# A change to a kernel

A Trainium2 kernel in Tile. Each change is traced through the code before it is run; then its result is given, and at the end why.

## The inputs

From the reference program:

~~~python
D_MODEL = 1024
BATCH = 1
SEQ = 256
DEPTH = 2
H_A = 8
D_A = 64
H_I = 4
D_I = 64
TOPK_MAX = 256
H_B = 4
D_B = 64
D_FF = 2816
CONV_W = 3
PLE_DIM = 256
ROPE_THETA = 10000.0
Q_BLOCK = 128
EPS = 1e-6
W_A = H_A * D_A
W_B = H_B * 2 * D_B
N_IN = W_A + D_A + D_A + H_I * D_I + D_I + H_I + 2 * (H_B * 2 * D_B) + W_B + 2 * D_MODEL
kernel_name = 'hybrid_dsa_diffattn_convffn_ple'
_drawn_inputs = setup_inputs
def setup_inputs(seed: int = 0) -> dict:
    key = jax.random.key(seed)
    ks = jax.random.split(key, 24)
    f32 = jnp.float32
    def nrm(k, shape, scale):
        return jax.random.normal(k, shape, f32) * scale
    def gain(k, shape):
        return 1.0 + 0.05 * jax.random.normal(k, shape, f32)
    return {
        'x': nrm(ks[0], (BATCH, SEQ, D_MODEL), 1.0),
        'p': nrm(ks[1], (DEPTH, BATCH, SEQ, PLE_DIM), 1.0),
        'g_mix_norm': gain(ks[2], (DEPTH, D_MODEL)),
        'w_in': nrm(ks[3], (DEPTH, D_MODEL, N_IN), D_MODEL ** -0.5),
        'g_qa': gain(ks[4], (DEPTH, D_A)),
        'g_ka': gain(ks[5], (DEPTH, D_A)),
        'g_qb': gain(ks[6], (DEPTH, D_B)),
        'g_kb': gain(ks[7], (DEPTH, D_B)),
        'lam_q1': nrm(ks[8], (DEPTH, D_B), 0.1),
        'lam_k1': nrm(ks[9], (DEPTH, D_B), 0.1),
        'lam_q2': nrm(ks[10], (DEPTH, D_B), 0.1),
        'lam_k2': nrm(ks[11], (DEPTH, D_B), 0.1),
        'g_subln': gain(ks[12], (DEPTH, 2 * D_B)),
        'w_branch_a': nrm(ks[13], (DEPTH, W_A, D_MODEL), W_A ** -0.5),
        'w_branch_b': nrm(ks[14], (DEPTH, W_B, D_MODEL), W_B ** -0.5),
        'w_out': nrm(ks[15], (DEPTH, D_MODEL, D_MODEL), D_MODEL ** -0.5),
        'g_ffn_norm': gain(ks[16], (DEPTH, D_MODEL)),
        'w_up': nrm(ks[17], (DEPTH, D_MODEL, 2 * D_FF), D_MODEL ** -0.5),
        'conv_w': nrm(ks[18], (DEPTH, CONV_W, 2 * D_FF), CONV_W ** -0.5),
        'conv_b': nrm(ks[19], (DEPTH, 2 * D_FF), 0.02),
        'w_down': nrm(ks[20], (DEPTH, D_FF, D_MODEL), D_FF ** -0.5),
        'g_ple_norm': gain(ks[21], (DEPTH, D_MODEL)),
        'w_ple_gate': nrm(ks[22], (DEPTH, D_MODEL, D_MODEL), D_MODEL ** -0.5),
        'w_ple_proj': nrm(ks[23], (DEPTH, PLE_DIM, D_MODEL), PLE_DIM ** -0.5),
    }
def setup_inputs(seed=0):
    import zlib
    import numpy as np
    out = dict(_drawn_inputs(seed))
    spreads = {}
    factors = {'g_qa': 6.04,
     'g_ka': 5.461,
     'lam_q1': 3.551,
     'lam_k2': 3.165,
     'conv_b': 2.766,
     'g_ple_norm': 4.495}
    for name, (base, spread) in spreads.items():
        noise = np.random.default_rng([zlib.crc32(name.encode()), seed]).standard_normal(out[name].shape)
        drawn = base * np.exp(spread * noise) if base else spread * noise
        out[name] = __import__('jax').numpy.asarray(drawn.astype(out[name].dtype))
    for name, factor in factors.items():
        out[name] = (out[name] * factor).astype(out[name].dtype)
    return out
~~~

## The kernel

This version passes the check below.

~~~python
import math
from contextlib import ExitStack
import concourse.bass as bass
import concourse.tile as tile
from concourse import mybir
from concourse.masks import make_identity
from concourse._compat import with_exitstack
F32 = mybir.dt.float32
F32R = mybir.dt.float32r
AF = mybir.ActivationFunctionType
ALU = mybir.AluOpType
AX = mybir.AxisListType
PSUM = bass.MemoryType.PSUM
P = 128
L = 256
D = 1024
DEPTH = 2
DFF = 2816
NF = DFF // P
KD = D // P
TOPK = 64
EPS = 1e-6
NEG = -1.0e30
SENT = -3.0e38
SENT_T = -2.0e38
C_IDX, C_QA, C_QB, C_KB, C_VB, C_G, C_BR, C_OUT, C_UP, C_DN, C_PG, C_PP = (
    0, 2, 4, 6, 8, 10, 18, 22, 26, 48, 59, 63)
NCHUNK = 64
N_IDX = 452
PREFETCH = 3
@with_exitstack
def decoder_kernel(ctx: ExitStack, tc: tile.TileContext, x, pT, ws, fc, tb, rope, out):
    nc = tc.nc
    const = ctx.enter_context(tc.tile_pool(name="const", bufs=1))
    wpool = ctx.enter_context(tc.tile_pool(name="wpool", bufs=1))
    blk = ctx.enter_context(tc.tile_pool(name="blk", bufs=8))
    sm = ctx.enter_context(tc.tile_pool(name="sm", bufs=2))
    T2 = dict(tag="t2", bufs=10)
    F4 = dict(tag="f4", bufs=3)
    ps_acc = ctx.enter_context(tc.tile_pool(name="ps_acc", bufs=4, space=PSUM))
    ps_tp = ctx.enter_context(tc.tile_pool(name="ps_tp", bufs=4, space=PSUM))
    h = const.tile([P, 2, D], F32, name="h")
    for i in range(2):
        nc.sync.dma_start(h[:, i, :], x[i * P:(i + 1) * P, :])
    nload = [0]
    ready = {}
    def load(idx):
        l, c = divmod(idx, NCHUNK)
        raw = wpool.tile([P, 2048], F32, name="raw", bufs=2)
        nc.sync.dma_start(raw, ws[l, c])
        wh = wpool.tile([P, 2048], F32R, name="wh", bufs=4)
        wl = wpool.tile([P, 2048], F32R, name="wl", bufs=4)
        nc.scalar.activation(wh, raw, AF.Copy)
        nc.vector.tensor_sub(wl, raw, wh.bitcast(F32))
        ready[idx] = (wh, wl)
    def chunk(l, c):
        idx = l * NCHUNK + c
        while nload[0] < min(idx + PREFETCH, DEPTH * NCHUNK):
            load(nload[0])
            nload[0] += 1
        return ready.pop(idx)
    fcs = []
    for l in range(DEPTH):
        f = const.tile([P, 201], F32, name=f"fc{l}")
        nc.scalar.dma_start(f, fc[l])
        fcs.append(f)
    rp = const.tile([P, 2, 2, 64], F32, name="rp")
    nc.scalar.dma_start(rp, rope)
    ident = const.tile([P, P], F32, name="ident")
    make_identity(nc, ident)
    cm = const.tile([P, L], F32, name="cm")
    nc.gpsimd.memset(cm, 0.0)
    nc.gpsimd.affine_select(out=cm[:, P:], in_=cm[:, P:], compare_op=ALU.is_ge, fill=NEG, base=0,
                            pattern=[[-1, P]], channel_multiplier=1)
    mhalf = const.tile([P, 8], F32, name="mhalf")
    nc.gpsimd.memset(mhalf, -0.5)
    def rpow(dst, src, mul, add):
        n = src.shape[1]
        t = sm.tile([P, 8], F32, name="pw", bufs=4)
        nc.gpsimd.tensor_scalar(t[:, :n], src, mul, add, op0=ALU.mult, op1=ALU.add)
        nc.gpsimd.tensor_tensor(dst, t[:, :n], mhalf[:, :n], op=ALU.pow)
    def row_rstd():
        rs = sm.tile([P, 2], F32, name="rstd", bufs=2)
        for i in range(2):
            ss = sm.tile([P, 1], F32, name="ss", bufs=2)
            junk = sm.tile([P, D], F32, name="junk", **F4)
            nc.scalar.activation(junk, h[:, i, :], AF.Square, accum_out=ss)
            rpow(rs[:, i:i + 1], ss, 1.0 / D, EPS)
        return rs
    def split_T(srcs, nk, scale, hi, lo):
        for k0 in range(0, nk, 2):
            pt = ps_tp.tile([P, 2, L], F32, name="tp")
            for j in range(2):
                for i in range(2):
                    nc.tensor.transpose(pt[:, j, i * P:(i + 1) * P],
                                        srcs[i][:, (k0 + j) * P:(k0 + j + 1) * P], ident)
            s = scale(k0)
            if s is None or isinstance(s, float):
                s = 1.0 if s is None else s
                nc.scalar.activation(hi[:, k0:k0 + 2, :], pt, AF.Copy, scale=s)
                nc.vector.scalar_tensor_tensor(lo[:, k0:k0 + 2, :], pt, s, hi[:, k0:k0 + 2, :].bitcast(F32),
                                               op0=ALU.mult, op1=ALU.subtract)
            else:
                for j in range(2):
                    s = scale(k0 + j)
                    nc.scalar.activation(hi[:, k0 + j, :], pt[:, j, :], AF.Copy, scale=s)
                    nc.vector.scalar_tensor_tensor(lo[:, k0 + j, :], pt[:, j, :], s,
                                                   hi[:, k0 + j, :].bitcast(F32),
                                                   op0=ALU.mult, op1=ALU.subtract)
    def hl(name):
        return (blk.tile([P, 8, L], F32R, tag="blk", name=name + "h"),
                blk.tile([P, 8, L], F32R, tag="blk", name=name + "l"))
    def gemm_a(xh, xl, ks, weights, n, evict):
        acc = [ps_acc.tile([P, 512], F32, name="acc") for _ in range(2)]
        for q, k in enumerate(ks):
            wh, wl = weights(q)
            for i in range(2):
                a, b = xh[:, k, i * P:(i + 1) * P], xl[:, k, i * P:(i + 1) * P]
                o = acc[i][:, :n]
                nc.tensor.matmul(o, a, wh, start=q == 0, stop=False)
                nc.tensor.matmul(o, a, wl, start=False, stop=False)
                nc.tensor.matmul(o, b, wh, start=False, stop=q == len(ks) - 1)
        for i in range(2):
            evict(i, acc[i])
    def stream(l, c0, n=512, per=4):
        cur = {}
        def w(q):
            c, r = divmod(q, per)
            if c not in cur:
                cur.clear()
                cur[c] = chunk(l, c0 + c)
            wh, wl = cur[c]
            return wh[:, r * 512:r * 512 + n], wl[:, r * 512:r * 512 + n]
        return w
    for l in range(DEPTH):
        lam_init = 0.8 - 0.6 * math.exp(-0.3 * l)
        f = fcs[l]
        t = sm.tile([P, 512], F32, name="tbl", **T2)
        nc.scalar.dma_start(t, tb[l])
        g_mix, g_ffn, g_ple = f[:, 0:8], f[:, 8:16], f[:, 16:24]
        cw = f[:, 24:200].rearrange("p (f c) -> p f c", c=4)
        gsub = sm.tile([P, 1], F32, name="gsub")
        nc.vector.tensor_scalar(gsub, f[:, 200:201], 1.0 - lam_init, None, op0=ALU.mult)
        lm = sm.tile([P, 4], F32, name="lm")
        lj = sm.tile([P, 2, 64], F32, name="lj")
        lv = t[:, 256:512].rearrange("p (a b) -> p a b", b=64)
        nc.vector.tensor_mul(lj, lv[:, 0:2, :], lv[:, 2:4, :])
        nc.vector.reduce_sum(lm[:, 0:2], lj, axis=AX.X)
        nc.scalar.activation(lm[:, 2:4], lm[:, 0:2], AF.Exp)
        nlam = sm.tile([P, 1], F32, name="nlam")
        nc.vector.tensor_sub(nlam, lm[:, 3:4], lm[:, 2:3])
        nc.vector.tensor_scalar(nlam, nlam, -lam_init, None, op0=ALU.add)
        rt = {}
        for gi, nm in enumerate(("qa", "ka", "qb", "kb")):
            tabs = sm.tile([P, 2, 2, 64], F32, name=f"rt_{nm}", bufs=1)
            g = t[:, gi * 64:(gi + 1) * 64]
            for i in range(2):
                nc.vector.tensor_mul(tabs[:, i, 0, :], rp[:, i, 0, :], g)
                for a, b in ((0, 32), (32, 0)):
                    nc.vector.tensor_mul(tabs[:, i, 1, a:a + 32], rp[:, i, 1, a:a + 32], g[:, b:b + 32])
            rt[nm] = tabs
        rt["i"] = rp
        rs = row_rstd()
        uh, ul = hl("u")
        split_T([h[:, 0, :], h[:, 1, :]], KD, lambda k: g_mix[:, k:k + 1], uh, ul)
        rsh = sm.tile([P, 2], F32, name="rsh")
        nc.vector.tensor_scalar(rsh, rs, 0.5, None, op0=ALU.mult)
        def project(c0, n, name):
            pr = [sm.tile([P, 512], F32, name=f"pr{name}", **T2) for _ in range(2)]
            def ev(i, acc):
                nc.scalar.activation(pr[i][:, :n], acc[:, :n], AF.Copy, scale=rs[:, i:i + 1])
            gemm_a(uh, ul, range(KD), stream(l, c0, n), n, ev)
            return pr
        def rope_rows(dst, src, n, tabs, i, dup=False):
            m1 = sm.tile([P, 8, 64], F32, name="m1", **T2)[:, :n, :]
            m2 = sm.tile([P, 8, 64], F32, name="m2", **T2)[:, :n, :]
            tA = tabs[:, i, 0, :].unsqueeze(1)
            nc.vector.tensor_mul(m1, src, tA.broadcast_to([P, n, 64]))
            for a, b in ((0, 32), (32, 0)):
                tB = tabs[:, i, 1, a:a + 32].unsqueeze(1)
                nc.vector.tensor_mul(m2[:, :, a:a + 32], src[:, :, b:b + 32], tB.broadcast_to([P, n, 32]))
            if dup:
                nc.vector.tensor_add(dst, m1.broadcast_to([P, 2, 64]), m2.broadcast_to([P, 2, 64]))
            else:
                nc.vector.tensor_add(dst, m1, m2)
        def head_ss(src, n):
            sq = sm.tile([P, 8, 64], F32, name="sq", **T2)[:, :n, :]
            ss = sm.tile([P, 8], F32, name="hss", bufs=3)
            nc.scalar.activation(sq, src, AF.Square)
            nc.vector.reduce_sum(ss[:, :n], sq, axis=AX.X)
            return ss[:, :n]
        def transposed(srcs, nb, dst):
            for b0 in range(0, nb, 2):
                n = min(2, nb - b0)
                pt = ps_tp.tile([P, 2, L], F32, name="tp")
                for j in range(n):
                    for i in range(2):
                        nc.tensor.transpose(pt[:, j, i * P:(i + 1) * P],
                                            srcs[i][:, (b0 + j) * P:(b0 + j + 1) * P], ident)
                nc.scalar.activation(dst[:, b0:b0 + n, :], pt[:, :n, :], AF.Copy)
        pi = project(C_IDX, N_IDX, "i")
        kk = []
        iq = []
        for i in range(2):
            v = pi[i]
            kki = sm.tile([P, 4, 64], F32, name="kk")
            rope_rows(kki[:, 0:2, :], v[:, 0:64].unsqueeze(1), 1, rt["ka"], i, dup=True)
            rope_rows(kki[:, 2:4, :], v[:, 384:448].unsqueeze(1), 1, rt["i"], i, dup=True)
            rk = sm.tile([P, 1], F32, name="rk")
            rpow(rk, head_ss(v[:, 0:64].unsqueeze(1), 1), 1.0 / 64, EPS)
            nc.vector.tensor_scalar(kki[:, 0:2, :], kki[:, 0:2, :], rk, None, op0=ALU.mult)
            kk.append(kki.rearrange("p a b -> p (a b)"))
            iqi = sm.tile([P, 4, 64], F32, name="iq")
            rope_rows(iqi, v[:, 128:384].rearrange("p (a b) -> p a b", b=64), 4, rt["i"], i)
            iq.append(iqi.rearrange("p a b -> p (a b)"))
        kT = sm.tile([P, 2, L], F32, name="kT", bufs=1)
        transposed(kk, 2, kT)
        iqT = sm.tile([P, 2, L], F32, name="iqT", **T2)
        transposed(iq, 2, iqT)
        mask = []
        for i in range(2):
            S = P * (i + 1)
            cmi = cm[:, 256 - S:]
            rel = sm.tile([P, 4, L], F32, name="rel", **F4)[:, :, :S]
            for r in range(2):
                ps = ps_tp.tile([P, 2, L], F32, name="tp")
                for b in range(2):
                    nc.tensor.matmul(ps[:, b, :S], iqT[r * 64:(r + 1) * 64, b, i * P:(i + 1) * P],
                                     kT[r * 64:(r + 1) * 64, 1, :S], start=True, stop=True)
                nc.scalar.activation(rel[:, r:4:2, :], ps[:, :, :S], AF.Relu)
            wv = sm.tile([P, 4], F32, name="wv")
            nc.vector.tensor_scalar(wv, pi[i][:, 448:452], 0.0625, None, op0=ALU.mult)
            sc = sm.tile([P, L], F32, name="sc")[:, :S]
            nc.vector.scalar_tensor_tensor(sc, rel[:, 0, :], wv[:, 0:1], cmi, op0=ALU.mult, op1=ALU.add)
            for hh in range(1, 4):
                nc.vector.scalar_tensor_tensor(sc, rel[:, hh, :], wv[:, hh:hh + 1], sc,
                                               op0=ALU.mult, op1=ALU.add)
            m8 = sm.tile([P, 8], F32, name="m8")
            for _ in range(TOPK // 8):
                nc.vector.max(m8, sc)
                nc.vector.match_replace(sc, m8, sc, SENT)
            mk = sm.tile([P, L], F32, name=f"mk{i}", bufs=1)[:, :S]
            nc.vector.tensor_scalar(mk, sc, SENT_T, NEG, op0=ALU.is_gt, op1=ALU.mult)
            if i == 0:
                nc.vector.tensor_add(mk, mk, cmi)
            mask.append(mk)
        def maps(qT, kTf, i, mk, rq, post):
            S = P * (i + 1)
            mx = sm.tile([P, 2, 4], F32, name="mx")
            nb = sm.tile([P, 2, 4], F32, name="nb")
            sums = sm.tile([P, 2, 4], F32, name="sums")
            rqv = rq.rearrange("p (b r) -> p r b", r=2)
            pe = blk.tile([P, 8, L], F32, tag="blk", name="pe")[:, :, :S]
            for hq in range(2):
                lgs = []
                for r in range(2):
                    ps = ps_tp.tile([P, 2, L], F32, name="tp")
                    for m in range(2):
                        b = 2 * hq + m
                        nc.tensor.matmul(ps[:, m, :S], qT[r * 64:(r + 1) * 64, b, i * P:(i + 1) * P],
                                         kTf(r, b)[:, :S], start=True, stop=True)
                    lg = sm.tile([P, 2, L], F32, name="lg", **T2)[:, :, :S]
                    nc.vector.tensor_add(lg, ps[:, :, :S], mk.unsqueeze(1).broadcast_to([P, 2, S]))
                    nc.vector.reduce_max(mx[:, r, 2 * hq:2 * hq + 2], lg, axis=AX.X)
                    lgs.append(lg)
                hs = slice(2 * hq, 2 * hq + 2)
                nc.vector.scalar_tensor_tensor(nb[:, :, hs], mx[:, :, hs], -1.0, rqv[:, :, hs],
                                               op0=ALU.mult, op1=ALU.mult)
                for r in range(2):
                    for m in range(2):
                        b = 2 * hq + m
                        nc.scalar.activation(pe[:, 2 * b + r, :], lgs[r][:, m, :], AF.Exp,
                                             bias=nb[:, r, b:b + 1], scale=rqv[:, r, b:b + 1],
                                             accum_out=sums[:, r, b:b + 1])
            return pe, sums
        def ptrans(src, nh, i):
            nb = i + 1
            dst = blk.tile([P, 16, P], F32, tag="blk", name="pt")
            n = nh * nb
            for a in range(0, n, 4):
                pt = ps_tp.tile([P, 4, P], F32, name="tp")
                for j in range(min(4, n - a)):
                    hh, sb = divmod(a + j, nb)
                    nc.tensor.transpose(pt[:, j, :], src[:, hh, sb * P:(sb + 1) * P], ident)
                nc.scalar.activation(dst[:, a:a + 4, :], pt, AF.Copy)
            return dst
        pq = project(C_QA, 512, "q")
        qr, rq = [], []
        for i in range(2):
            v = pq[i].rearrange("p (a b) -> p a b", b=64)
            q = sm.tile([P, 512], F32, name="qr", **T2)
            rope_rows(q.rearrange("p (a b) -> p a b", b=64), v, 8, rt["qa"], i)
            r_ = sm.tile([P, 8], F32, name="rq", bufs=4)
            rpow(r_, head_ss(v, 8), 1.0, 64 * EPS)
            qr.append(q)
            rq.append(r_)
        qaT = sm.tile([P, 4, L], F32, name="qaT", **F4)
        transposed(qr, 4, qaT)
        ob2 = blk.tile([P, 2, D], F32, tag="blk", name="ob2")
        obf = [ob2[:, i, :] for i in range(2)]
        for i in range(2):
            pe, sums = maps(qaT, lambda r, b: kT[r * 64:(r + 1) * 64, 0, :], i, mask[i], rq[i], None)
            pt = ptrans(pe, 8, i)
            po = ps_tp.tile([P, 8, 64], F32, name="tp")
            for hh in range(8):
                for sb in range(i + 1):
                    nc.tensor.matmul(po[:, hh, :], pt[:, hh * (i + 1) + sb, :], pi[sb][:, 64:128],
                                     start=sb == 0, stop=sb == i)
            rcp = sm.tile([P, 2, 4], F32, name="rcp")
            nc.vector.reciprocal(rcp, sums)
            nc.vector.tensor_mul(obf[i][:, 0:512].rearrange("p (b r c) -> p b r c", r=2, c=64),
                                 po.rearrange("p (b r) c -> p b r c", r=2),
                                 rcp.rearrange("p r b -> p b r").unsqueeze(3).broadcast_to([P, 4, 2, 64]))
        pq = project(C_QB, 512, "q")
        qr, rq = [], []
        for i in range(2):
            v = pq[i].rearrange("p (a b) -> p a b", b=64)
            q = sm.tile([P, 512], F32, name="qr", **T2)
            rope_rows(q.rearrange("p (a b) -> p a b", b=64), v, 8, rt["qb"], i)
            r_ = sm.tile([P, 8], F32, name="rq", bufs=4)
            rpow(r_, head_ss(v, 8), 1.0, 64 * EPS)
            qr.append(q)
            rq.append(r_)
        qbT = sm.tile([P, 4, L], F32, name="qbT", **F4)
        transposed(qr, 4, qbT)
        pk = project(C_KB, 512, "q")
        kr = []
        for i in range(2):
            v = pk[i].rearrange("p (a b) -> p a b", b=64)
            k_ = sm.tile([P, 512], F32, name="qr", **T2)
            k3 = k_.rearrange("p (a b) -> p a b", b=64)
            rope_rows(k3, v, 8, rt["kb"], i)
            r_ = sm.tile([P, 8], F32, name="rkb")
            rpow(r_, head_ss(v, 8), 1.0 / 64, EPS)
            nc.vector.tensor_mul(k3, k3, r_.unsqueeze(2).broadcast_to([P, 8, 64]))
            kr.append(k_)
        kbT = sm.tile([P, 4, L], F32, name="kbT", **F4)
        transposed(kr, 4, kbT)
        vb = project(C_VB, 512, "v")
        for i in range(2):
            pe, sums = maps(qbT, lambda r, b: kbT[r * 64:(r + 1) * 64, b, :], i, cm[:, P - i * P:],
                            rq[i], None)
            rcp = sm.tile([P, 2, 4], F32, name="rcp")
            nc.vector.reciprocal(rcp, sums)
            cf = sm.tile([P, 4], F32, name="cf")
            nc.vector.scalar_tensor_tensor(cf, rcp[:, 1, :], nlam, sums[:, 0, :], op0=ALU.mult, op1=ALU.mult)
            for hh in range(4):
                nc.vector.scalar_tensor_tensor(pe[:, 2 * hh, :], pe[:, 2 * hh + 1, :], cf[:, hh:hh + 1],
                                               pe[:, 2 * hh, :], op0=ALU.mult, op1=ALU.add)
            pt = ptrans(pe[:, 0:8:2, :], 4, i)
            po = ps_tp.tile([P, 4, P], F32, name="tp")
            for hh in range(4):
                for sb in range(i + 1):
                    nc.tensor.matmul(po[:, hh, :], pt[:, hh * (i + 1) + sb, :],
                                     vb[sb][:, hh * P:(hh + 1) * P], start=sb == 0, stop=sb == i)
            sq = sm.tile([P, 4, P], F32, name="sq", **T2)
            ss = sm.tile([P, 4], F32, name="oss")
            nc.scalar.activation(sq, po, AF.Square)
            nc.vector.reduce_sum(ss, sq, axis=AX.X)
            r1 = rcp[:, 0, :]
            for _ in range(2):
                nc.vector.tensor_mul(ss, ss, r1)
            ff = sm.tile([P, 4], F32, name="ff")
            rpow(ff, ss, 1.0 / P, EPS)
            nc.vector.tensor_mul(ff, ff, r1)
            nc.vector.tensor_mul(obf[i][:, 512:].rearrange("p (b c) -> p b c", c=P), po,
                                 ff.unsqueeze(2).broadcast_to([P, 4, P]))
        tg = [blk.tile([P, 2, D], F32, tag="blk", name=f"tg{g}") for g in range(2)]
        for g in range(2):
            for hf in range(2):
                def ev(i, acc):
                    nc.scalar.activation(tg[g][:, i, hf * 512:(hf + 1) * 512], acc, AF.Tanh,
                                         scale=rsh[:, i:i + 1])
                gemm_a(uh, ul, range(KD), stream(l, C_G + 4 * g + 2 * hf), 512, ev)
        oh, ol = hl("o")
        split_T(obf, 8, lambda k: 1.0 if k < 4 else gsub, oh, ol)
        mix = [blk.tile([P, 2, D], F32, tag="blk", name="mix")][0]
        for hf in range(2):
            cs = slice(hf * 512, (hf + 1) * 512)
            def ev_a(i, acc):
                nc.vector.scalar_tensor_tensor(mix[:, i, cs], tg[0][:, i, cs], 1.0, acc,
                                               op0=ALU.add, op1=ALU.mult)
            gemm_a(oh, ol, range(4), stream(l, C_BR + 2 * hf), 512, ev_a)
            def ev_b(i, acc):
                nc.vector.scalar_tensor_tensor(tg[1][:, i, cs], tg[1][:, i, cs], 1.0, acc,
                                               op0=ALU.add, op1=ALU.mult)
                nc.vector.tensor_add(mix[:, i, cs], mix[:, i, cs], tg[1][:, i, cs])
            gemm_a(oh, ol, range(4, 8), stream(l, C_BR + 2 * hf + 1), 512, ev_b)
        mh, ml = hl("m")
        split_T([mix[:, 0, :], mix[:, 1, :]], KD, lambda k: 0.5, mh, ml)
        for hf in range(2):
            cs = slice(hf * 512, (hf + 1) * 512)
            def ev(i, acc):
                nc.vector.tensor_add(h[:, i, cs], h[:, i, cs], acc)
            gemm_a(mh, ml, range(KD), stream(l, C_OUT + 2 * hf), 512, ev)
        rs = row_rstd()
        un = blk.tile([P, 2, D], F32, tag="blk", name="un")
        for i in range(2):
            nc.vector.tensor_scalar(un[:, i, :], h[:, i, :], rs[:, i:i + 1], None, op0=ALU.mult)
        uh, ul = hl("u")
        split_T([un[:, 0, :], un[:, 1, :]], KD, lambda k: g_ffn[:, k:k + 1], uh, ul)
        gh, gl = [], []
        for fb in range(NF):
            wh, wl = chunk(l, C_UP + fb)
            wh = wh.rearrange("p (k s f) -> p k s f", s=2, f=P)
            wl = wl.rearrange("p (k s f) -> p k s f", s=2, f=P)
            cc = []
            for s in range(2):
                pu = ps_tp.tile([P, 512], F32, name="tp")[:, :L]
                for k in range(KD):
                    nc.tensor.matmul(pu, wh[:, k, s, :], uh[:, k, :], start=k == 0, stop=False)
                    nc.tensor.matmul(pu, wh[:, k, s, :], ul[:, k, :], start=False, stop=False)
                    nc.tensor.matmul(pu, wl[:, k, s, :], uh[:, k, :], start=False, stop=k == KD - 1)
                c = sm.tile([P, L], F32, name="cv", **T2)
                w = cw[:, s * NF + fb, :]
                nc.scalar.activation(c, pu, AF.Identity, bias=w[:, 3:4], scale=w[:, 2:3])
                for sh in (1, 2):
                    nc.vector.scalar_tensor_tensor(c[:, sh:], pu[:, :L - sh], w[:, 2 - sh:3 - sh], c[:, sh:],
                                                   op0=ALU.mult, op1=ALU.add)
                cc.append(c)
            nc.scalar.activation(cc[0], cc[0], AF.Gelu_apprx_tanh)
            nc.vector.tensor_mul(cc[1], cc[1], cc[0])
            if fb % 8 == 0:
                a, b = hl("g")
                gh.append(a)
                gl.append(b)
            nc.scalar.activation(gh[-1][:, fb % 8, :], cc[1], AF.Copy)
            nc.vector.tensor_sub(gl[-1][:, fb % 8, :], cc[1], gh[-1][:, fb % 8, :].bitcast(F32))
        dn = {}
        def wdn(c):
            if c not in dn:
                dn[c] = chunk(l, C_DN + c)
            return dn[c]
        for hf in range(2):
            cs = slice(hf * 512, (hf + 1) * 512)
            acc = [ps_acc.tile([P, 512], F32, name="acc") for _ in range(2)]
            for k in range(NF):
                c, r = divmod(hf * NF + k, 4)
                wh, wl = wdn(c)
                wh, wl = wh[:, r * 512:(r + 1) * 512], wl[:, r * 512:(r + 1) * 512]
                for i in range(2):
                    a = gh[k // 8][:, k % 8, i * P:(i + 1) * P]
                    b = gl[k // 8][:, k % 8, i * P:(i + 1) * P]
                    nc.tensor.matmul(acc[i], a, wh, start=k == 0, stop=False)
                    nc.tensor.matmul(acc[i], a, wl, start=False, stop=False)
                    nc.tensor.matmul(acc[i], b, wh, start=False, stop=k == NF - 1)
            for i in range(2):
                nc.vector.tensor_add(h[:, i, cs], h[:, i, cs], acc[i])
        rs = row_rstd()
        nc.vector.tensor_scalar(rs, rs, 0.5, None, op0=ALU.mult)
        uh, ul = hl("u")
        split_T([h[:, 0, :], h[:, 1, :]], KD, lambda k: g_ple[:, k:k + 1], uh, ul)
        sg = blk.tile([P, 2, D], F32, tag="blk", name="sg")
        for hf in range(2):
            def ev(i, acc):
                nc.scalar.activation(sg[:, i, hf * 512:(hf + 1) * 512], acc, AF.Tanh, scale=rs[:, i:i + 1])
            gemm_a(uh, ul, range(KD), stream(l, C_PG + 2 * hf), 512, ev)
        px = sm.tile([P, 2, L], F32, name="px", **T2)
        nc.scalar.dma_start(px, pT[l])
        ph = sm.tile([P, 2, L], F32R, name="ph", **T2)
        pl = sm.tile([P, 2, L], F32R, name="pl", **T2)
        nc.scalar.activation(ph, px, AF.Copy)
        nc.vector.tensor_sub(pl, px, ph.bitcast(F32))
        wh, wl = chunk(l, C_PP)
        for hf in range(2):
            cs = slice(hf * 512, (hf + 1) * 512)
            def ev(i, acc):
                nc.vector.scalar_tensor_tensor(sg[:, i, cs], sg[:, i, cs], 1.0, acc, op0=ALU.add, op1=ALU.mult)
                nc.vector.scalar_tensor_tensor(h[:, i, cs], sg[:, i, cs], 0.5, h[:, i, cs],
                                               op0=ALU.mult, op1=ALU.add)
            gemm_a(ph, pl, range(2),
                   lambda q: (wh[:, (2 * hf + q) * 512:(2 * hf + q + 1) * 512],
                              wl[:, (2 * hf + q) * 512:(2 * hf + q + 1) * 512]), 512, ev)
    for i in range(2):
        nc.sync.dma_start(out[i * P:(i + 1) * P, :], h[:, i, :])
def _layout(np, inp):
    def kc(w):
        return w.reshape(w.shape[0] // P, P, w.shape[1])
    def a_chunks(w):
        k, n = w.shape
        w = kc(w).reshape(k // P, P, n // 512, 512).transpose(2, 0, 1, 3)
        w = w.reshape(-1, P, 512)
        return w.reshape(-1, 4, P, 512).transpose(0, 2, 1, 3).reshape(-1, P, 2048)
    ws = []
    for l in range(DEPTH):
        w_in = inp["w_in"][l]
        parts = []
        wi = np.concatenate([w_in[:, 512:964], np.zeros((D, 512 - N_IDX), np.float32)], axis=1)
        parts.append(a_chunks(wi))
        for c0, c1 in ((0, 512), (964, 1476), (1476, 1988), (1988, 2500), (2500, 3524), (3524, 4548)):
            parts.append(a_chunks(w_in[:, c0:c1]))
        a, b = a_chunks(inp["w_branch_a"][l]), a_chunks(inp["w_branch_b"][l])
        parts += [a[0:1], b[0:1], a[1:2], b[1:2]]
        parts.append(a_chunks(inp["w_out"][l]))
        up = inp["w_up"][l].reshape(KD, P, 2, NF, P).transpose(3, 1, 0, 2, 4)
        parts.append(up.reshape(NF, P, 2048))
        parts.append(a_chunks(inp["w_down"][l]))
        parts.append(a_chunks(inp["w_ple_gate"][l]))
        parts.append(a_chunks(inp["w_ple_proj"][l]))
        ws.append(np.concatenate(parts, axis=0))
    ws = np.stack(ws)
    fc = []
    tb = []
    for l in range(DEPTH):
        cw = np.concatenate([inp["conv_w"][l], inp["conv_b"][l][None]], axis=0)
        cw = cw.reshape(4, 2 * NF, P).transpose(2, 1, 0).reshape(P, -1)
        gs = [inp[k][l].reshape(KD, P).T for k in ("g_mix_norm", "g_ffn_norm", "g_ple_norm")]
        fc.append(np.concatenate(gs + [cw, inp["g_subln"][l].reshape(P, 1)], axis=1))
        row = np.concatenate([inp[k][l] for k in ("g_qa", "g_ka", "g_qb", "g_kb",
                                                  "lam_q1", "lam_q2", "lam_k1", "lam_k2")])
        tb.append(np.broadcast_to(row[None], (P, 512)))
    pT = inp["p"][:, 0].transpose(0, 2, 1).reshape(DEPTH, 2, P, L).transpose(0, 2, 1, 3)
    inv = (1.0 / (np.float32(10000.0) ** (np.arange(0, 64, 2, dtype=np.float32) / np.float32(64)))).astype(np.float32)
    ang = np.arange(L, dtype=np.float32)[:, None] * inv[None, :]
    c, s = np.cos(ang).astype(np.float32), np.sin(ang).astype(np.float32)
    rope = np.stack([np.concatenate([c, c], 1), np.concatenate([-s, s], 1)], axis=1)
    rope = rope.reshape(2, P, 2, 64).transpose(1, 0, 2, 3)
    return {"x": inp["x"][0], "pT": pT, "ws": ws, "fc": np.stack(fc), "tb": np.stack(tb), "rope": rope}
def kernel(**inputs):
    import numpy as np
    import concourse.bacc as bacc
    from concourse.bass_utils import run_bass_kernel_spmd
    inp = {k: np.asarray(v) for k, v in inputs.items()}
    nc = bacc.Bacc("TRN2", target_bir_lowering=False, num_devices=1)
    arrays, args = {}, []
    for name, a in _layout(np, inp).items():
        a = np.ascontiguousarray(a)
        arrays[name] = a
        args.append(nc.dram_tensor(name, a.shape, mybir.dt.from_np(a.dtype), kind="ExternalInput").ap())
    out = nc.dram_tensor("out", (L, D), F32, kind="ExternalOutput").ap()
    with tile.TileContext(nc) as tc:
        decoder_kernel(tc, *args, out)
    r = run_bass_kernel_spmd(nc, [arrays], core_ids=[0])
    return r.results[0]["out"].reshape(1, L, D)
~~~

## The check

Each version is built for the chip and then run in the instruction-level simulator with its race detector on. The run must end, and the outputs must be finite and agree with the reference within bounds. A version can fail by a data race, a semaphore race, a deadlock, NaN or inf, wrong values, a read of memory that it has not written, or a refusal by the build. The simulator fills memory that was never written with NaN and refuses most reads of bytes that still belong to an earlier tile. Tile gives a tile its slot at its first write; tiles of one tag take their slots in the order in which the code first writes them, while other ready work may be reordered; a deadlock over slots is found when the kernel is built.

## Change 1, to the kernel above

~~~diff
--- before.py
+++ after.py
@@ -23,8 +23,8 @@
 NEG = -1.0e30
 SENT = -3.0e38
 SENT_T = -2.0e38
-C_IDX, C_QA, C_QB, C_KB, C_VB, C_G, C_BR, C_OUT, C_UP, C_DN, C_PG, C_PP = (
-    0, 2, 4, 6, 8, 10, 18, 22, 26, 48, 59, 63)
+C_IDX, C_QB, C_KB, C_VB, C_QA, C_G, C_BR, C_OUT, C_PP, C_UP, C_DN, C_PG = (
+    0, 2, 4, 6, 8, 10, 18, 22, 26, 27, 49, 60)
 NCHUNK = 64
 N_IDX = 452
 PREFETCH = 3
@@ -40,18 +40,24 @@
     ps_acc = ctx.enter_context(tc.tile_pool(name="ps_acc", bufs=4, space=PSUM))
     ps_tp = ctx.enter_context(tc.tile_pool(name="ps_tp", bufs=4, space=PSUM))
     h = const.tile([P, 2, D], F32, name="h")
-    for i in range(2):
-        nc.sync.dma_start(h[:, i, :], x[i * P:(i + 1) * P, :])
+    HALF = [slice(0, 512), slice(512, D)]
+    xv = x.rearrange("(i p) d -> p i d", p=P)
+    nc.sync.dma_start(h[:, :, HALF[0]], xv[:, :, HALF[0]])
     nload = [0]
     ready = {}
     def load(idx):
         l, c = divmod(idx, NCHUNK)
         raw = wpool.tile([P, 2048], F32, name="raw", bufs=2)
-        nc.sync.dma_start(raw, ws[l, c])
         wh = wpool.tile([P, 2048], F32R, name="wh", bufs=4)
         wl = wpool.tile([P, 2048], F32R, name="wl", bufs=4)
-        nc.scalar.activation(wh, raw, AF.Copy)
-        nc.vector.tensor_sub(wl, raw, wh.bitcast(F32))
+        step = 512 if idx == 0 else 2048
+        for a in range(0, 2048, step):
+            nc.sync.dma_start(raw[:, a:a + step], ws[l, c][:, a:a + step])
+        if idx == 0:
+            nc.sync.dma_start(h[:, :, HALF[1]], xv[:, :, HALF[1]])
+        for a in range(0, 2048, step):
+            nc.scalar.activation(wh[:, a:a + step], raw[:, a:a + step], AF.Copy)
+            nc.vector.tensor_sub(wl[:, a:a + step], raw[:, a:a + step], wh[:, a:a + step].bitcast(F32))
         ready[idx] = (wh, wl)
     def chunk(l, c):
         idx = l * NCHUNK + c
@@ -79,16 +85,21 @@
         t = sm.tile([P, 8], F32, name="pw", bufs=4)
         nc.gpsimd.tensor_scalar(t[:, :n], src, mul, add, op0=ALU.mult, op1=ALU.add)
         nc.gpsimd.tensor_tensor(dst, t[:, :n], mhalf[:, :n], op=ALU.pow)
-    def row_rstd():
+    def sq_half(ss, hf):
+        for i in range(2):
+            junk = sm.tile([P, 512], F32, name="junk", **T2)
+            nc.scalar.activation(junk, h[:, i, HALF[hf]], AF.Square, scale=1.0 / 32, accum_out=ss[hf][:, i:i + 1])
+    def new_ss():
+        return [sm.tile([P, 2], F32, name=f"ss{a}") for a in range(2)]
+    def rstd(ss):
         rs = sm.tile([P, 2], F32, name="rstd", bufs=2)
-        for i in range(2):
-            ss = sm.tile([P, 1], F32, name="ss", bufs=2)
-            junk = sm.tile([P, D], F32, name="junk", **F4)
-            nc.scalar.activation(junk, h[:, i, :], AF.Square, accum_out=ss)
-            rpow(rs[:, i:i + 1], ss, 1.0 / D, EPS)
+        t = sm.tile([P, 2], F32, name="sst", bufs=2)
+        nc.gpsimd.tensor_scalar(t, ss[0], 1.0, EPS, op0=ALU.mult, op1=ALU.add)
+        nc.gpsimd.tensor_tensor(t, t, ss[1], op=ALU.add)
+        nc.gpsimd.tensor_tensor(rs, t, mhalf[:, :2], op=ALU.pow)
         return rs
-    def split_T(srcs, nk, scale, hi, lo):
-        for k0 in range(0, nk, 2):
+    def split_T(srcs, ks, scale, hi, lo):
+        for k0 in range(ks[0], ks[-1] + 1, 2):
             pt = ps_tp.tile([P, 2, L], F32, name="tp")
             for j in range(2):
                 for i in range(2):
@@ -132,6 +143,7 @@
             wh, wl = cur[c]
             return wh[:, r * 512:r * 512 + n], wl[:, r * 512:r * 512 + n]
         return w
+    HALVES = [range(0, 4), range(4, 8)]
     for l in range(DEPTH):
         lam_init = 0.8 - 0.6 * math.exp(-0.3 * l)
         f = fcs[l]
@@ -160,9 +172,16 @@
                     nc.vector.tensor_mul(tabs[:, i, 1, a:a + 32], rp[:, i, 1, a:a + 32], g[:, b:b + 32])
             rt[nm] = tabs
         rt["i"] = rp
-        rs = row_rstd()
-        uh, ul = hl("u")
-        split_T([h[:, 0, :], h[:, 1, :]], KD, lambda k: g_mix[:, k:k + 1], uh, ul)
+        if l == 0:
+            ss = new_ss()
+            uh, ul = hl("u")
+            for hf in range(2):
+                hs = HALVES[hf]
+                split_T([h[:, 0, :], h[:, 1, :]], hs, lambda k: g_mix[:, k:k + 1], uh, ul)
+                sq_half(ss, hf)
+        else:
+            uh, ul, ss = nxt
+        rs = rstd(ss)
         rsh = sm.tile([P, 2], F32, name="rsh")
         nc.vector.tensor_scalar(rsh, rs, 0.5, None, op0=ALU.mult)
         def project(c0, n, name):
@@ -217,33 +236,6 @@
         transposed(kk, 2, kT)
         iqT = sm.tile([P, 2, L], F32, name="iqT", **T2)
         transposed(iq, 2, iqT)
-        mask = []
-        for i in range(2):
-            S = P * (i + 1)
-            cmi = cm[:, 256 - S:]
-            rel = sm.tile([P, 4, L], F32, name="rel", **F4)[:, :, :S]
-            for r in range(2):
-                ps = ps_tp.tile([P, 2, L], F32, name="tp")
-                for b in range(2):
-                    nc.tensor.matmul(ps[:, b, :S], iqT[r * 64:(r + 1) * 64, b, i * P:(i + 1) * P],
-                                     kT[r * 64:(r + 1) * 64, 1, :S], start=True, stop=True)
-                nc.scalar.activation(rel[:, r:4:2, :], ps[:, :, :S], AF.Relu)
-            wv = sm.tile([P, 4], F32, name="wv")
-            nc.vector.tensor_scalar(wv, pi[i][:, 448:452], 0.0625, None, op0=ALU.mult)
-            sc = sm.tile([P, L], F32, name="sc")[:, :S]
-            nc.vector.scalar_tensor_tensor(sc, rel[:, 0, :], wv[:, 0:1], cmi, op0=ALU.mult, op1=ALU.add)
-            for hh in range(1, 4):
-                nc.vector.scalar_tensor_tensor(sc, rel[:, hh, :], wv[:, hh:hh + 1], sc,
-                                               op0=ALU.mult, op1=ALU.add)
-            m8 = sm.tile([P, 8], F32, name="m8")
-            for _ in range(TOPK // 8):
-                nc.vector.max(m8, sc)
-                nc.vector.match_replace(sc, m8, sc, SENT)
-            mk = sm.tile([P, L], F32, name=f"mk{i}", bufs=1)[:, :S]
-            nc.vector.tensor_scalar(mk, sc, SENT_T, NEG, op0=ALU.is_gt, op1=ALU.mult)
-            if i == 0:
-                nc.vector.tensor_add(mk, mk, cmi)
-            mask.append(mk)
         def maps(qT, kTf, i, mk, rq, post):
             S = P * (i + 1)
             mx = sm.tile([P, 2, 4], F32, name="mx")
@@ -284,33 +276,6 @@
                     nc.tensor.transpose(pt[:, j, :], src[:, hh, sb * P:(sb + 1) * P], ident)
                 nc.scalar.activation(dst[:, a:a + 4, :], pt, AF.Copy)
             return dst
-        pq = project(C_QA, 512, "q")
-        qr, rq = [], []
-        for i in range(2):
-            v = pq[i].rearrange("p (a b) -> p a b", b=64)
-            q = sm.tile([P, 512], F32, name="qr", **T2)
-            rope_rows(q.rearrange("p (a b) -> p a b", b=64), v, 8, rt["qa"], i)
-            r_ = sm.tile([P, 8], F32, name="rq", bufs=4)
-            rpow(r_, head_ss(v, 8), 1.0, 64 * EPS)
-            qr.append(q)
-            rq.append(r_)
-        qaT = sm.tile([P, 4, L], F32, name="qaT", **F4)
-        transposed(qr, 4, qaT)
-        ob2 = blk.tile([P, 2, D], F32, tag="blk", name="ob2")
-        obf = [ob2[:, i, :] for i in range(2)]
-        for i in range(2):
-            pe, sums = maps(qaT, lambda r, b: kT[r * 64:(r + 1) * 64, 0, :], i, mask[i], rq[i], None)
-            pt = ptrans(pe, 8, i)
-            po = ps_tp.tile([P, 8, 64], F32, name="tp")
-            for hh in range(8):
-                for sb in range(i + 1):
-                    nc.tensor.matmul(po[:, hh, :], pt[:, hh * (i + 1) + sb, :], pi[sb][:, 64:128],
-                                     start=sb == 0, stop=sb == i)
-            rcp = sm.tile([P, 2, 4], F32, name="rcp")
-            nc.vector.reciprocal(rcp, sums)
-            nc.vector.tensor_mul(obf[i][:, 0:512].rearrange("p (b r c) -> p b r c", r=2, c=64),
-                                 po.rearrange("p (b r) c -> p b r c", r=2),
-                                 rcp.rearrange("p r b -> p b r").unsqueeze(3).broadcast_to([P, 4, 2, 64]))
         pq = project(C_QB, 512, "q")
         qr, rq = [], []
         for i in range(2):
@@ -336,7 +301,36 @@
             kr.append(k_)
         kbT = sm.tile([P, 4, L], F32, name="kbT", **F4)
         transposed(kr, 4, kbT)
+        mask = []
+        for i in range(2):
+            S = P * (i + 1)
+            cmi = cm[:, 256 - S:]
+            rel = sm.tile([P, 4, L], F32, name="rel", **F4)[:, :, :S]
+            for r in range(2):
+                ps = ps_tp.tile([P, 2, L], F32, name="tp")
+                for b in range(2):
+                    nc.tensor.matmul(ps[:, b, :S], iqT[r * 64:(r + 1) * 64, b, i * P:(i + 1) * P],
+                                     kT[r * 64:(r + 1) * 64, 1, :S], start=True, stop=True)
+                nc.scalar.activation(rel[:, r:4:2, :], ps[:, :, :S], AF.Relu)
+            wv = sm.tile([P, 4], F32, name="wv")
+            nc.vector.tensor_scalar(wv, pi[i][:, 448:452], 0.0625, None, op0=ALU.mult)
+            sc = sm.tile([P, L], F32, name="sc")[:, :S]
+            nc.vector.scalar_tensor_tensor(sc, rel[:, 0, :], wv[:, 0:1], cmi, op0=ALU.mult, op1=ALU.add)
+            for hh in range(1, 4):
+                nc.vector.scalar_tensor_tensor(sc, rel[:, hh, :], wv[:, hh:hh + 1], sc,
+                                               op0=ALU.mult, op1=ALU.add)
+            m8 = sm.tile([P, 8], F32, name="m8")
+            for _ in range(TOPK // 8):
+                nc.vector.max(m8, sc)
+                nc.vector.match_replace(sc, m8, sc, SENT)
+            mk = sm.tile([P, L], F32, name=f"mk{i}", bufs=1)[:, :S]
+            nc.vector.tensor_scalar(mk, sc, SENT_T, NEG, op0=ALU.is_gt, op1=ALU.mult)
+            if i == 0:
+                nc.vector.tensor_add(mk, mk, cmi)
+            mask.append(mk)
         vb = project(C_VB, 512, "v")
+        ob2 = blk.tile([P, 2, D], F32, tag="blk", name="ob2")
+        obf = [ob2[:, i, :] for i in range(2)]
         for i in range(2):
             pe, sums = maps(qbT, lambda r, b: kbT[r * 64:(r + 1) * 64, b, :], i, cm[:, P - i * P:],
                             rq[i], None)
@@ -365,40 +359,78 @@
             nc.vector.tensor_mul(ff, ff, r1)
             nc.vector.tensor_mul(obf[i][:, 512:].rearrange("p (b c) -> p b c", c=P), po,
                                  ff.unsqueeze(2).broadcast_to([P, 4, P]))
+        pq = project(C_QA, 512, "q")
+        qr, rq = [], []
+        for i in range(2):
+            v = pq[i].rearrange("p (a b) -> p a b", b=64)
+            q = sm.tile([P, 512], F32, name="qr", **T2)
+            rope_rows(q.rearrange("p (a b) -> p a b", b=64), v, 8, rt["qa"], i)
+            r_ = sm.tile([P, 8], F32, name="rq", bufs=4)
+            rpow(r_, head_ss(v, 8), 1.0, 64 * EPS)
+            qr.append(q)
+            rq.append(r_)
+        qaT = sm.tile([P, 4, L], F32, name="qaT", **F4)
+        transposed(qr, 4, qaT)
+        for i in range(2):
+            pe, sums = maps(qaT, lambda r, b: kT[r * 64:(r + 1) * 64, 0, :], i, mask[i], rq[i], None)
+            pt = ptrans(pe, 8, i)
+            po = ps_tp.tile([P, 8, 64], F32, name="tp")
+            for hh in range(8):
+                for sb in range(i + 1):
+                    nc.tensor.matmul(po[:, hh, :], pt[:, hh * (i + 1) + sb, :], pi[sb][:, 64:128],
+                                     start=sb == 0, stop=sb == i)
+            rcp = sm.tile([P, 2, 4], F32, name="rcp")
+            nc.vector.reciprocal(rcp, sums)
+            nc.vector.tensor_mul(obf[i][:, 0:512].rearrange("p (b r c) -> p b r c", r=2, c=64),
+                                 po.rearrange("p (b r) c -> p b r c", r=2),
+                                 rcp.rearrange("p r b -> p b r").unsqueeze(3).broadcast_to([P, 4, 2, 64]))
         tg = [blk.tile([P, 2, D], F32, tag="blk", name=f"tg{g}") for g in range(2)]
-        for g in range(2):
+        for g in (1, 0):
             for hf in range(2):
                 def ev(i, acc):
-                    nc.scalar.activation(tg[g][:, i, hf * 512:(hf + 1) * 512], acc, AF.Tanh,
-                                         scale=rsh[:, i:i + 1])
-                gemm_a(uh, ul, range(KD), stream(l, C_G + 4 * g + 2 * hf), 512, ev)
+                    nc.scalar.activation(tg[g][:, i, HALF[hf]], acc, AF.Tanh, scale=rsh[:, i:i + 1])
+                gemm_a(uh, ul, range(KD), stream(l, C_G + 4 * (1 - g) + 2 * hf), 512, ev)
         oh, ol = hl("o")
-        split_T(obf, 8, lambda k: 1.0 if k < 4 else gsub, oh, ol)
-        mix = [blk.tile([P, 2, D], F32, tag="blk", name="mix")][0]
-        for hf in range(2):
-            cs = slice(hf * 512, (hf + 1) * 512)
+        split_T(obf, HALVES[1], lambda k: gsub, oh, ol)
+        for hf in range(2):
+            def ev_b(i, acc):
+                o = tg[1][:, i, HALF[hf]]
+                nc.vector.scalar_tensor_tensor(o, o, 1.0, acc, op0=ALU.add, op1=ALU.mult)
+            gemm_a(oh, ol, range(4, 8), stream(l, C_BR + hf), 512, ev_b)
+        split_T(obf, HALVES[0], lambda k: 1.0, oh, ol)
+        mh, ml = hl("m")
+        for hf in range(2):
             def ev_a(i, acc):
-                nc.vector.scalar_tensor_tensor(mix[:, i, cs], tg[0][:, i, cs], 1.0, acc,
-                                               op0=ALU.add, op1=ALU.mult)
-            gemm_a(oh, ol, range(4), stream(l, C_BR + 2 * hf), 512, ev_a)
-            def ev_b(i, acc):
-                nc.vector.scalar_tensor_tensor(tg[1][:, i, cs], tg[1][:, i, cs], 1.0, acc,
-                                               op0=ALU.add, op1=ALU.mult)
-                nc.vector.tensor_add(mix[:, i, cs], mix[:, i, cs], tg[1][:, i, cs])
-            gemm_a(oh, ol, range(4, 8), stream(l, C_BR + 2 * hf + 1), 512, ev_b)
-        mh, ml = hl("m")
-        split_T([mix[:, 0, :], mix[:, 1, :]], KD, lambda k: 0.5, mh, ml)
-        for hf in range(2):
-            cs = slice(hf * 512, (hf + 1) * 512)
+                o = tg[0][:, i, HALF[hf]]
+                nc.vector.scalar_tensor_tensor(o, o, 1.0, acc, op0=ALU.add, op1=ALU.mult)
+                nc.vector.tensor_add(o, o, tg[1][:, i, HALF[hf]])
+            gemm_a(oh, ol, range(4), stream(l, C_BR + 2 + hf), 512, ev_a)
+            split_T([tg[0][:, 0, :], tg[0][:, 1, :]], HALVES[hf], lambda k: 0.5, mh, ml)
+        px = sm.tile([P, 2, L], F32, name="px", **T2)
+        nc.scalar.dma_start(px, pT[l])
+        ph = sm.tile([P, 2, L], F32R, name="ph", **T2)
+        pl = sm.tile([P, 2, L], F32R, name="pl", **T2)
+        nc.scalar.activation(ph, px, AF.Copy)
+        nc.vector.tensor_sub(pl, px, ph.bitcast(F32))
+        ss = new_ss()
+        for hf in range(2):
             def ev(i, acc):
-                nc.vector.tensor_add(h[:, i, cs], h[:, i, cs], acc)
+                nc.vector.tensor_add(h[:, i, HALF[hf]], h[:, i, HALF[hf]], acc)
             gemm_a(mh, ml, range(KD), stream(l, C_OUT + 2 * hf), 512, ev)
-        rs = row_rstd()
+            sq_half(ss, hf)
+        rs = rstd(ss)
         un = blk.tile([P, 2, D], F32, tag="blk", name="un")
-        for i in range(2):
-            nc.vector.tensor_scalar(un[:, i, :], h[:, i, :], rs[:, i:i + 1], None, op0=ALU.mult)
         uh, ul = hl("u")
-        split_T([un[:, 0, :], un[:, 1, :]], KD, lambda k: g_ffn[:, k:k + 1], uh, ul)
+        for hf in range(2):
+            for i in range(2):
+                nc.vector.tensor_scalar(un[:, i, HALF[hf]], h[:, i, HALF[hf]], rs[:, i:i + 1], None, op0=ALU.mult)
+            split_T([un[:, 0, :], un[:, 1, :]], HALVES[hf], lambda k: g_ffn[:, k:k + 1], uh, ul)
+        pp = blk.tile([P, 2, D], F32, tag="blk", name="pp")
+        pw = stream(l, C_PP)
+        for hf in range(2):
+            def ev(i, acc):
+                nc.scalar.activation(pp[:, i, HALF[hf]], acc, AF.Copy, scale=0.5)
+            gemm_a(ph, pl, range(2), lambda q: pw(2 * hf + q), 512, ev)
         gh, gl = [], []
         for fb in range(NF):
             wh, wl = chunk(l, C_UP + fb)
@@ -446,33 +478,30 @@
                     nc.tensor.matmul(acc[i], b, wh, start=False, stop=k == NF - 1)
             for i in range(2):
                 nc.vector.tensor_add(h[:, i, cs], h[:, i, cs], acc[i])
-        rs = row_rstd()
+            if hf == 0:
+                ss = new_ss()
+                uh, ul = hl("u")
+            split_T([h[:, 0, :], h[:, 1, :]], HALVES[hf], lambda k: g_ple[:, k:k + 1], uh, ul)
+            sq_half(ss, hf)
+        rs = rstd(ss)
         nc.vector.tensor_scalar(rs, rs, 0.5, None, op0=ALU.mult)
-        uh, ul = hl("u")
-        split_T([h[:, 0, :], h[:, 1, :]], KD, lambda k: g_ple[:, k:k + 1], uh, ul)
-        sg = blk.tile([P, 2, D], F32, tag="blk", name="sg")
+        last = l == DEPTH - 1
+        if not last:
+            g_nxt = fcs[l + 1][:, 0:8]
+            nxt = (*hl("u"), new_ss())
         for hf in range(2):
             def ev(i, acc):
-                nc.scalar.activation(sg[:, i, hf * 512:(hf + 1) * 512], acc, AF.Tanh, scale=rs[:, i:i + 1])
+                hv = h[:, i, HALF[hf]]
+                sg = sm.tile([P, 512], F32, name="sg", **T2)
+                nc.scalar.activation(sg, acc, AF.Tanh, scale=rs[:, i:i + 1])
+                nc.vector.scalar_tensor_tensor(sg, sg, 1.0, pp[:, i, HALF[hf]], op0=ALU.add, op1=ALU.mult)
+                nc.vector.tensor_add(hv, hv, sg)
+                if last:
+                    nc.sync.dma_start(out[i * P:(i + 1) * P, HALF[hf]], hv)
             gemm_a(uh, ul, range(KD), stream(l, C_PG + 2 * hf), 512, ev)
-        px = sm.tile([P, 2, L], F32, name="px", **T2)
-        nc.scalar.dma_start(px, pT[l])
-        ph = sm.tile([P, 2, L], F32R, name="ph", **T2)
-        pl = sm.tile([P, 2, L], F32R, name="pl", **T2)
-        nc.scalar.activation(ph, px, AF.Copy)
-        nc.vector.tensor_sub(pl, px, ph.bitcast(F32))
-        wh, wl = chunk(l, C_PP)
-        for hf in range(2):
-            cs = slice(hf * 512, (hf + 1) * 512)
-            def ev(i, acc):
-                nc.vector.scalar_tensor_tensor(sg[:, i, cs], sg[:, i, cs], 1.0, acc, op0=ALU.add, op1=ALU.mult)
-                nc.vector.scalar_tensor_tensor(h[:, i, cs], sg[:, i, cs], 0.5, h[:, i, cs],
-                                               op0=ALU.mult, op1=ALU.add)
-            gemm_a(ph, pl, range(2),
-                   lambda q: (wh[:, (2 * hf + q) * 512:(2 * hf + q + 1) * 512],
-                              wl[:, (2 * hf + q) * 512:(2 * hf + q + 1) * 512]), 512, ev)
-    for i in range(2):
-        nc.sync.dma_start(out[i * P:(i + 1) * P, :], h[:, i, :])
+            if not last:
+                split_T([h[:, 0, :], h[:, 1, :]], HALVES[hf], lambda k: g_nxt[:, k:k + 1], *nxt[:2])
+                sq_half(nxt[2], hf)
 def _layout(np, inp):
     def kc(w):
         return w.reshape(w.shape[0] // P, P, w.shape[1])
@@ -487,16 +516,16 @@
         parts = []
         wi = np.concatenate([w_in[:, 512:964], np.zeros((D, 512 - N_IDX), np.float32)], axis=1)
         parts.append(a_chunks(wi))
-        for c0, c1 in ((0, 512), (964, 1476), (1476, 1988), (1988, 2500), (2500, 3524), (3524, 4548)):
+        for c0, c1 in ((964, 1476), (1476, 1988), (1988, 2500), (0, 512), (3524, 4548), (2500, 3524)):
             parts.append(a_chunks(w_in[:, c0:c1]))
         a, b = a_chunks(inp["w_branch_a"][l]), a_chunks(inp["w_branch_b"][l])
-        parts += [a[0:1], b[0:1], a[1:2], b[1:2]]
+        parts += [b, a]
         parts.append(a_chunks(inp["w_out"][l]))
+        parts.append(a_chunks(inp["w_ple_proj"][l]))
         up = inp["w_up"][l].reshape(KD, P, 2, NF, P).transpose(3, 1, 0, 2, 4)
         parts.append(up.reshape(NF, P, 2048))
         parts.append(a_chunks(inp["w_down"][l]))
         parts.append(a_chunks(inp["w_ple_gate"][l]))
-        parts.append(a_chunks(inp["w_ple_proj"][l]))
         ws.append(np.concatenate(parts, axis=0))
     ws = np.stack(ws)
     fc = []
@@ -528,7 +557,7 @@
         arrays[name] = a
         args.append(nc.dram_tensor(name, a.shape, mybir.dt.from_np(a.dtype), kind="ExternalInput").ap())
     out = nc.dram_tensor("out", (L, D), F32, kind="ExternalOutput").ap()
-    with tile.TileContext(nc) as tc:
+    with tile.TileContext(nc, schedule_with_timeline_sim=True) as tc:
         decoder_kernel(tc, *args, out)
     r = run_bass_kernel_spmd(nc, [arrays], core_ids=[0])
     return r.results[0]["out"].reshape(1, L, D)
~~~

### Trace

1. Hunks in order.
   - Chunk constants renumbered.
   - `x` load split into column halves of `h`. The second half's DMA moves into `load`, under `if idx == 0`. Chunk 0 is loaded in quarters.
   - `row_rstd` becomes `sq_half`/`new_ss`/`rstd`. `junk` moves from F4 to T2, and `ss0`, `ss1`, `sst` are new small tiles. `split_T` takes a range.
   - `HALVES` added. For `l == 0`, `u` is built per half; otherwise `nxt` is used.
   - Mask and QA blocks move later. `ob2` is first written in the B loop.
   - Gates run 1 then 0. Branch B precedes A, and `mix` is replaced by `tg[0]`. `px/ph/pl` move up.
   - `pp` (blk) is computed before the FFN. The PLE `u` starts inside the down loop, `sg` moves to T2, and `nxt` is written in the PLE.
   - `_layout` reordered. `schedule_with_timeline_sim=True` added.

2. Chunk numbering. IDX 0-1, QB 2-3, KB 4-5, VB 6-7, QA 8-9, G 10-17, BR 18-21, OUT 22-25, PP 26, UP 27-48, DN 49-59, PG 60-63.
   - `_layout` appends idx, 964, 1476, 1988, 0, 3524 (2 column blocks, 4 chunks), 2500 (4), b (2), a (2), out (4), proj (1), up (22), down (11), gate (4). The sum is 64.
   - Gate g=1 reads `C_G + 4 * (1 - g)` = 10, whose columns start at 3524. g=0 reads 14, with columns from 2500. In the old layout g=0 took 2500, so the pairing is kept.
   - Branch B uses 18, 19 and A uses 20, 21, matching `[b, a]`.
   - Consumption is ascending, so `ready.pop(idx)` finds its entry. `pw(2 * hf + q)` takes q from 0 to 3 in one chunk. The numbering closes.

3. `sq_half` and `rstd`. `scale=1.0 / 32` inside Square gives sum(h²)/1024 = sum/D. `t = ss0 + EPS`, then `+ ss1`, then the power -0.5: the same formula. All GpSimd operands are SBUF tiles. Tile's semaphores order these three Pool instructions, which share `t`, and all operate on the same partitions. This closes numerically, provided `h` holds its data.

4. Who writes `h[:, :, 512:1024]` before its first read? The writes in program order:
   - Before the loop: `nc.sync.dma_start(h[:, :, HALF[0]], xv[:, :, HALF[0]])`, covering columns 0-511 only.
   - The other half: `if idx == 0: nc.sync.dma_start(h[:, :, HALF[1]], xv[:, :, HALF[1]])`, inside `load`.
   - `load` is a Python function called only from `chunk`. `chunk` is called from `stream`'s `w(q)`, from the FFN loop and from `wdn`. No call stands between its definition and `for l in range(DEPTH)`.

5. Layer 0 by hand. The preamble makes the tables: `t`, `gsub`, `lj`, `nlam`, `rt`. None calls `chunk`. Then `if l == 0`:
   - hf=0: `split_T(..., range(0, 4), ...)` has k0 = 0, 2. It transposes columns 0-127, 128-255, 256-383 and 384-511, which are written. `sq_half(ss, 0)` reads columns 0-511, also written.
   - hf=1: range(4, 8) has k0 = 4, 6. The first instruction is `nc.tensor.transpose(pt[:, 0, 0:128], srcs[0][:, 512:640], ident)`. It reads `h[:, 0, 512:640]`.
   - Then `sq_half(ss, 1)` reads `h[:, i, 512:1024]`.
   - Only afterwards does `project(C_IDX, ...)` call `gemm_a`, whose `weights(0)` reaches `chunk(0, 0)` and `load(0)`. The h DMA is traced there.

6. Could reordering save it? Dependencies come from the order in which accesses are traced. The transpose and Square precede the DMA, so the DMA is a write after read on those bytes and must wait for them. The scheduler cannot move it ahead. `h` has no earlier writer of columns 512-1023. The reads meet bytes never written, on every schedule.

7. Consequence. The simulator has NaN in those bytes. Values from them would go into `uh/ul` blocks 4-7 and `ss[1]`, then `rs`, and so every projected row. The primary event is the read of unwritten memory; NaN further on is its result.

8. The build comes before the simulation, so slot deadlock needs a check. In blk during the FFN: `pp`, `uh`, `ul`, then three pairs gh/gl (fb = 0, 8, 16), 9 tiles over 8 slots. Does `gl` of fb=16 wait in a cycle?
   - It needs `uh` or `ul` released, which follows the matmuls of fb=21.
   - Those need tp banks (4), freed by conv instructions that do not touch `gl`, and cv tiles in T2. The deferred subtractions hold `cc[1]` for fb 16-21, that is 6, plus `cc[0]` of the current trip: 7 of 10.
   - Weight slots are freed by the matmuls. Other ready work may be scheduled ahead, so no forced cycle exists here; it costs overlap.

9. The down loop in the same way. Live: `pp` and six g tiles, 7. The new `uh` takes the eighth and `ul` waits for a g tile. hf=1 matmuls for k=0..7 release the first pair. They need `acc` (4 banks, 2 new) and weights, neither depending on `ul`. Two tp banks are held by the pending `lo` writes, leaving two. This is progressable too, though it relies on the scheduler passing over a waiting write.

10. Other tags.
    - F4: `qbT`, `kbT` and one `rel` make 3 of 3. `rel` of i=1 follows the release of i=0. `qaT` comes after the B maps.
    - T2 during QB: `pi` 2, `iqT` 1, `pq` 2, `m1`, `m2`, `qr` make 8 of 10.
    - `rq` has 4 buffers for 4 tiles.
    - blk at the branches: `ob2, tg1, tg0, oh, ol` plus `mh, ml` is at most 7, with `uh, ul` released after the gates.
    - `nxt` comes after the g tiles have gone.

11. Late accesses. The PLE ev for hf updates `hv` after the transposes of the PLE `u`, which are traced earlier. `nxt` halves read `h` after their own update. Output DMAs follow each `tensor_add` in program order, covering both halves and both i. PE never reads PSUM, and `ev` evacuates by ScalarE. `pp` holds 0.5·proj, so (tanh+1)·pp equals the former product.

12. Weighing. The certain fault is the layer-0 read of `h[:, :, 512:]` ahead of its only load. The nine-tile blk pressure is a possible build deadlock, but a progressing order exists. NaN would be only the downstream face of the first fault. The forecast is a failure by a read of memory never written, in the second half of layer 0's `h`.

Verdict before the run: it reads memory that it has not written, or goes out of bounds (chance of passing: 3 in 100).

### Result

The version read memory that it had not written, or went out of bounds.

~~~text
RuntimeError: Attempt to read data for sbuf tensor h_73 (id: 6) accessed memory that's uninitialized
~~~

## Trying a fix

Steps 4 and 5 found this fault: the message's `h_73` is the tile `h`, whose columns 512-1023 layer 0 reads before `load(0)` is traced. The repair must trace that load before the loop; calling it there keeps the chosen queue order, chunk 0 before `HALF[1]`.

~~~diff
--- before.py
+++ after.py
@@ -66,4 +66,6 @@
             nload[0] += 1
         return ready.pop(idx)
+    load(0)
+    nload[0] = 1
     fcs = []
     for l in range(DEPTH):
~~~

With `load(0)` traced before the loop, both halves of `h` have a writer ahead of every transpose and Square. `nload[0] = 1` makes `chunk(0, 0)` load only 1 and 2, so no chunk is loaded twice and four `wh` and `wl` slots suffice. The earlier split of chunk 0 may shift the schedule, and the nine `blk` tiles over eight slots remain a risk, though the failing version had already been built with them. Chance of passing: 88 in 100.

The patched version passed the check.

The run confirms that the missing writer was the fault and that the slots close with `schedule_with_timeline_sim=True` kept; the patched version was not run on a chip. The patch cures the fault. It gives up no part of the change, only the lazy first load. The word "must" in the try was too strict: the `HALF[1]` DMA only has to be traced before the first transpose of `h[:, 0, 512:640]`, by any call. Another place to mend is that DMA itself, issued directly after that of `HALF[0]`, at the price of queueing it ahead of chunk 0.

## Why change 1 failed

The deciding rule comes from the code's trace order and Tile's dependency tracking: a DMA traced after a read is a write that waits for that read, so it cannot supply the read's data. Before the change, a plain loop ahead of the layers loaded whole rows of `x`, so no reader depended on when `load` was first called.

A chip would meet the fault too (not run): the instruction order makes it transpose and square leftover SBUF contents, giving wrong `uh`, `ul` and `rs`.

The trace in hindsight. The forecast was right, and by the true cause. Steps 4 to 6 decided it and hold: the writers and callers, the first reader, and no rescue by reordering. The counts hold on recount: 64 chunks, nine blk tiles over 8 slots in the FFN, seven at the branches. Steps 8 and 9 rested partly on the scheduler passing over a waiting write, which the check allows but which the trace did not follow through in full. The patched version keeps the same blk pressure and the timeline option, and it was built and passed, so neither brings a deadlock there.

To carry over. When a change moves a load into a lazily called Python helper, find the helper's first call in trace order and check that every reader of those bytes is traced after it.
